# Matmul order in the GLA chunk-state, GLA output and retention output stages

A Trainium2 kernel in Tile, reviewed for correctness before it was run.

## The reference

~~~python
import math
import jax, jax.numpy as jnp
from jax import lax
import numpy as np
D_MODEL = 1024
BATCH = 1
SEQ = 256
DEPTH = 2
N_HEADS = 4
BRANCH_W = D_MODEL // 2
N_BRANCH = 3
GLA_DK = D_MODEL // 16
GLA_DV = BRANCH_W // N_HEADS
GLA_RANK = 16
GLA_TAU = 16.0
GLA_CHUNK = 64
RET_DK = D_MODEL // 16
RET_DV = BRANCH_W // N_HEADS
RET_CHUNK = 128
RET_ROPE_BASE = 10000.0
DIL_HD = BRANCH_W // N_HEADS
DIL_GROUPS = ((128, 1), (512, 4), (2048, 16))
N_DIL = len(DIL_GROUPS)
ROPE_THETA = 500000.0
ROPE_DIMS = DIL_HD // 4
D_FF = -(-8 * D_MODEL // (3 * 256)) * 256
ALPHA = (2 * DEPTH) ** 0.25
BETA = (8 * DEPTH) ** -0.25
IN_WIDTHS = (N_HEADS * GLA_DK, N_HEADS * GLA_DK, BRANCH_W, BRANCH_W, GLA_RANK,
             N_HEADS * RET_DK, N_HEADS * RET_DK, BRANCH_W, BRANCH_W,
             N_DIL * BRANCH_W, N_DIL * BRANCH_W, N_DIL * BRANCH_W,
             N_BRANCH * D_MODEL)
D_IN = sum(IN_WIDTHS)
IN_SPLITS = tuple(int(s) for s in np.cumsum(IN_WIDTHS)[:-1])
kernel_name = 'hybrid_gated_gla_retention_dilated_attn'
F32 = jnp.float32
def _layer_norm(x, g, b, eps=1e-5):
    xf = x.astype(F32)
    mu = jnp.mean(xf, axis=-1, keepdims=True)
    var = jnp.mean(jnp.square(xf - mu), axis=-1, keepdims=True)
    return ((xf - mu) * lax.rsqrt(var + eps) * g.astype(F32) + b.astype(F32)).astype(x.dtype)
def _head_rms_norm(o, g, eps=1e-6):
    B, S, H, D = o.shape
    y = o * lax.rsqrt(jnp.mean(jnp.square(o), axis=-1, keepdims=True) + eps)
    return (y * g.astype(F32).reshape(H, D)).reshape(B, S, H * D)
def _head_group_norm(o, g, eps=1e-5):
    B, S, H, D = o.shape
    mu = jnp.mean(o, axis=-1, keepdims=True)
    var = jnp.mean(jnp.square(o - mu), axis=-1, keepdims=True)
    y = (o - mu) * lax.rsqrt(var + eps)
    return (y * g.astype(F32).reshape(H, D)).reshape(B, S, H * D)
def _rotary(x, pos, n_rot, base):
    half = n_rot // 2
    inv = base ** (-jnp.arange(half, dtype=F32) * 2.0 / n_rot)
    ang = pos[:, None] * inv[None, :]
    cos = jnp.cos(ang)[None, :, None, :]
    sin = jnp.sin(ang)[None, :, None, :]
    xf = x.astype(F32)
    x1 = xf[..., :half]
    x2 = xf[..., half:n_rot]
    return jnp.concatenate([x1 * cos - x2 * sin, x2 * cos + x1 * sin, xf[..., n_rot:]], axis=-1)
def _gla_chunked(q, k, v, log_a):
    B, S, H, DK = q.shape
    DV = v.shape[-1]
    C = GLA_CHUNK
    N = S // C
    q = q.astype(F32).reshape(B, N, C, H, DK) * (DK ** -0.5)
    k = k.astype(F32).reshape(B, N, C, H, DK)
    v = v.astype(F32).reshape(B, N, C, H, DV)
    b = jnp.cumsum(log_a.astype(F32).reshape(B, N, C, H, DK), axis=2)
    b_last = b[:, :, -1:]
    q_s = q * jnp.exp(b)
    k_s = k * jnp.exp(-b)
    causal = jnp.tril(jnp.ones((C, C), dtype=bool))
    att = jnp.where(causal, jnp.einsum('bnihd,bnjhd->bnhij', q_s, k_s), 0.0)
    o_intra = jnp.einsum('bnhij,bnjhe->bnihe', att, v)
    kv = jnp.einsum('bnjhd,bnjhe->bnhde', k * jnp.exp(b_last - b), v)
    decay = jnp.exp(b_last[:, :, 0])
    def step(state, inp):
        dec, kv_n = inp
        return dec[..., None] * state + kv_n, state
    s0 = jnp.zeros((B, H, DK, DV), F32)
    _, s_prev = lax.scan(step, s0, (jnp.moveaxis(decay, 1, 0), jnp.moveaxis(kv, 1, 0)))
    s_prev = jnp.moveaxis(s_prev, 0, 1)
    o_inter = jnp.einsum('bnihd,bnhde->bnihe', q_s, s_prev)
    return (o_intra + o_inter).reshape(B, S, H, DV)
def _retention_chunked(q, k, v):
    B, S, H, DK = q.shape
    DV = v.shape[-1]
    C = RET_CHUNK
    N = S // C
    log_g = jnp.log1p(-jnp.exp2(-5.0 - jnp.arange(H, dtype=F32)))
    q = q.astype(F32).reshape(B, N, C, H, DK)
    k = k.astype(F32).reshape(B, N, C, H, DK) * (DK ** -0.5)
    v = v.astype(F32).reshape(B, N, C, H, DV)
    idx = jnp.arange(C, dtype=F32)
    diff = idx[:, None] - idx[None, :]
    dmat = jnp.where(diff >= 0, jnp.exp(jnp.maximum(diff, 0.0)[None] * log_g[:, None, None]), 0.0)
    att = jnp.einsum('bnihd,bnjhd->bnhij', q, k) * dmat
    o_intra = jnp.einsum('bnhij,bnjhe->bnihe', att, v)
    q_dec = q * jnp.exp((idx + 1.0)[:, None] * log_g[None, :])[:, :, None]
    k_dec = k * jnp.exp((C - 1.0 - idx)[:, None] * log_g[None, :])[:, :, None]
    kv = jnp.einsum('bnjhd,bnjhe->bnhde', k_dec, v)
    chunk_decay = jnp.exp(C * log_g)[:, None, None]
    def step(state, kv_n):
        return chunk_decay * state + kv_n, state
    s0 = jnp.zeros((B, H, DK, DV), F32)
    _, s_prev = lax.scan(step, s0, jnp.moveaxis(kv, 1, 0))
    s_prev = jnp.moveaxis(s_prev, 0, 1)
    o_inter = jnp.einsum('bnihd,bnhde->bnihe', q_dec, s_prev)
    return (o_intra + o_inter).reshape(B, S, H, DV)
def _dilated_window_attention(q, k, v, window, dilation):
    B, S, H, D = q.shape
    span = window // dilation
    n = S // dilation
    nb = -(-n // span)
    n_pad = nb * span
    def strided(t):
        t = t.astype(F32).reshape(B, n, dilation, H, D)
        return jnp.pad(t, ((0, 0), (0, n_pad - n), (0, 0), (0, 0), (0, 0)))
    def band(t):
        tp = jnp.pad(t, ((0, 0), (span, 0), (0, 0), (0, 0), (0, 0))).reshape(B, nb + 1, span, dilation, H, D)
        return jnp.concatenate([tp[:, :-1], tp[:, 1:]], axis=2)
    qb = strided(q).reshape(B, nb, span, dilation, H, D)
    kb = band(strided(k))
    vb = band(strided(v))
    s = jnp.einsum('bnichd,bnjchd->bnchij', qb, kb) * (D ** -0.5)
    i = jnp.arange(span)[:, None]
    j = jnp.arange(2 * span)[None, :]
    dist = i + span - j
    key_idx = jnp.arange(nb)[:, None, None] * span + j[None] - span
    mask = (dist >= 0)[None] & (dist <= span)[None] & (key_idx >= 0)
    s = jnp.where(mask[None, :, None, None], s, -jnp.inf)
    m = jnp.max(s, axis=-1)
    p = jnp.exp(s - m[..., None])
    den = jnp.sum(p, axis=-1)
    o = jnp.einsum('bnchij,bnjchd->bnichd', p, vb) / jnp.moveaxis(den, -1, 2)[..., None]
    lse = jnp.moveaxis(m + jnp.log(den), -1, 2)
    o = o.reshape(B, n_pad, dilation, H, D)[:, :n].reshape(B, S, H, D)
    lse = lse.reshape(B, n_pad, dilation, H)[:, :n].reshape(B, S, H)
    return o, lse
def _mixer(x, w_in, w_gla_a2, b_gla_a, gla_norm_g, ret_norm_g, w_branch, b_gate, w_out):
    B, S, _ = x.shape
    pos = jnp.arange(S, dtype=F32)
    proj = x @ w_in
    (gq, gk, gv, gr, ga, rq, rk, rv, rg, dq, dk, dv, gate) = jnp.split(proj, IN_SPLITS, axis=-1)
    log_a = jax.nn.log_sigmoid((ga @ w_gla_a2 + b_gla_a).astype(F32)) / GLA_TAU
    o_a = _gla_chunked(gq.reshape(B, S, N_HEADS, GLA_DK), gk.reshape(B, S, N_HEADS, GLA_DK),
                       gv.reshape(B, S, N_HEADS, GLA_DV), log_a.reshape(B, S, N_HEADS, GLA_DK))
    o_a = _head_rms_norm(o_a, gla_norm_g) * jax.nn.silu(gr.astype(F32))
    q_r = _rotary(rq.reshape(B, S, N_HEADS, RET_DK), pos, RET_DK, RET_ROPE_BASE)
    k_r = _rotary(rk.reshape(B, S, N_HEADS, RET_DK), pos, RET_DK, RET_ROPE_BASE)
    o_b = _retention_chunked(q_r, k_r, rv.reshape(B, S, N_HEADS, RET_DV))
    o_b = _head_group_norm(o_b, ret_norm_g) * jax.nn.silu(rg.astype(F32))
    dq = dq.reshape(B, S, N_DIL, N_HEADS, DIL_HD)
    dk = dk.reshape(B, S, N_DIL, N_HEADS, DIL_HD)
    dv = dv.reshape(B, S, N_DIL, N_HEADS, DIL_HD)
    outs = []
    lses = []
    for g, (window, dilation) in enumerate(DIL_GROUPS):
        qg = _rotary(dq[:, :, g], pos, ROPE_DIMS, ROPE_THETA)
        kg = _rotary(dk[:, :, g], pos, ROPE_DIMS, ROPE_THETA)
        o_g, lse_g = _dilated_window_attention(qg, kg, dv[:, :, g], window, dilation)
        outs.append(o_g)
        lses.append(lse_g)
    wts = jax.nn.softmax(jnp.stack(lses, axis=0), axis=0)
    o_c = jnp.sum(wts[..., None] * jnp.stack(outs, axis=0), axis=0).reshape(B, S, BRANCH_W)
    y_a = o_a.astype(x.dtype) @ w_branch[0]
    y_b = o_b.astype(x.dtype) @ w_branch[1]
    y_c = o_c.astype(x.dtype) @ w_branch[2]
    gates = jax.nn.sigmoid((gate + b_gate).astype(F32)).reshape(B, S, N_BRANCH, D_MODEL).astype(x.dtype)
    merged = gates[:, :, 0] * y_a + gates[:, :, 1] * y_b + gates[:, :, 2] * y_c
    return merged @ w_out
def _swiglu(x, w_gate, w_up, w_down):
    return (jax.nn.silu(x @ w_gate) * (x @ w_up)) @ w_down
def setup_inputs(seed: int = 0) -> dict:
    key = jax.random.key(seed)
    ks = jax.random.split(key, 16)
    nrm = jax.random.normal
    return {
        'x': nrm(ks[0], (BATCH, SEQ, D_MODEL), F32),
        'w_in': nrm(ks[1], (DEPTH, D_MODEL, D_IN), F32) * D_MODEL ** -0.5,
        'w_gla_a2': nrm(ks[2], (DEPTH, GLA_RANK, N_HEADS * GLA_DK), F32) * GLA_RANK ** -0.5,
        'b_gla_a': 0.1 * nrm(ks[3], (DEPTH, N_HEADS * GLA_DK), F32),
        'gla_norm_g': 1.0 + 0.02 * nrm(ks[4], (DEPTH, BRANCH_W), F32),
        'ret_norm_g': 1.0 + 0.02 * nrm(ks[5], (DEPTH, BRANCH_W), F32),
        'w_branch': nrm(ks[6], (DEPTH, N_BRANCH, BRANCH_W, D_MODEL), F32) * BRANCH_W ** -0.5,
        'b_gate': 0.02 * nrm(ks[7], (DEPTH, N_BRANCH * D_MODEL), F32),
        'w_out': nrm(ks[8], (DEPTH, D_MODEL, D_MODEL), F32) * (D_MODEL ** -0.5 * BETA),
        'ln1_g': 1.0 + 0.02 * nrm(ks[9], (DEPTH, D_MODEL), F32),
        'ln1_b': 0.02 * nrm(ks[10], (DEPTH, D_MODEL), F32),
        'w_ffn_gate': nrm(ks[11], (DEPTH, D_MODEL, D_FF), F32) * D_MODEL ** -0.5,
        'w_ffn_up': nrm(ks[12], (DEPTH, D_MODEL, D_FF), F32) * D_MODEL ** -0.5,
        'w_ffn_down': nrm(ks[13], (DEPTH, D_FF, D_MODEL), F32) * (D_FF ** -0.5 * BETA),
        'ln2_g': 1.0 + 0.02 * nrm(ks[14], (DEPTH, D_MODEL), F32),
        'ln2_b': 0.02 * nrm(ks[15], (DEPTH, D_MODEL), F32),
    }
def reference(x, w_in, w_gla_a2, b_gla_a, gla_norm_g, ret_norm_g, w_branch, b_gate, w_out,
              ln1_g, ln1_b, w_ffn_gate, w_ffn_up, w_ffn_down, ln2_g, ln2_b):
    for l in range(DEPTH):
        h = _mixer(x, w_in[l], w_gla_a2[l], b_gla_a[l], gla_norm_g[l], ret_norm_g[l],
                   w_branch[l], b_gate[l], w_out[l])
        x = _layer_norm(ALPHA * x + h, ln1_g[l], ln1_b[l])
        f = _swiglu(x, w_ffn_gate[l], w_ffn_up[l], w_ffn_down[l])
        x = _layer_norm(ALPHA * x + f, ln2_g[l], ln2_b[l])
    return x
_drawn_inputs = setup_inputs
def setup_inputs(seed=0):
    import zlib
    import numpy as np
    out = dict(_drawn_inputs(seed))
    spreads = {}
    factors = {'w_gla_a2': 3.372, 'b_gla_a': 8.0, 'gla_norm_g': 8.0, 'ret_norm_g': 8.0, 'b_gate': 8.0}
    for name, (base, spread) in spreads.items():
        noise = np.random.default_rng([zlib.crc32(name.encode()), seed]).standard_normal(out[name].shape)
        drawn = base * np.exp(spread * noise) if base else spread * noise
        out[name] = __import__('jax').numpy.asarray(drawn.astype(out[name].dtype))
    for name, factor in factors.items():
        out[name] = (out[name] * factor).astype(out[name].dtype)
    return out
~~~

## The kernel before

This version passed the check below.

Parts that the change does not touch are left out, as marked.

~~~python
import math
from contextlib import ExitStack
import concourse.bass as bass
import concourse.tile as tile
from concourse import mybir
from concourse._compat import with_exitstack
F32 = mybir.dt.float32
F32R = mybir.dt.float32r
U32 = mybir.dt.uint32
AF = mybir.ActivationFunctionType
OP = mybir.AluOpType
AX = mybir.AxisListType
D = 1024
S = 256
L = 2
H = 4
FF = 2816
KT = D // 128
NPAIR = (FF - 512) // 256
ALPHA = (2 * L) ** 0.25
SCALE = 128 ** -0.5
NEG = -3.0e38
DIL = ((128, 1), (512, 4), (2048, 16))
NR = 24
N4 = 7
N2 = 10
STAGE = 6
AHEAD = 12
HOP = 150
OWN = 125
LAG = 2500
MARGIN = 2400
SHORT = 300
WARM = 7
READY = 500
CALM = 500
BACKLOG = 2500
SWITCH = 1500
SWAP = [(i + 16) % 32 for i in range(32)]
UNITS = 60 + 36 + 8 + 8 + 4 + 6 * NPAIR
COLS = {}
# ... lines 42 to 46 left out
NCONST = _n
@with_exitstack
def trunk(ctx: ExitStack, tc: tile.TileContext, wst, xt_in, x_in, cst, tri, pcol, wga, wa2, lnp, out):
    nc = tc.nc
    sb = ctx.enter_context(tc.tile_pool(name="sb", bufs=1))
    dram = ctx.enter_context(tc.tile_pool(name="dram", bufs=1, space=bass.MemoryType.DRAM))
    psp = ctx.enter_context(tc.tile_pool(name="ps", bufs=1, space=bass.MemoryType.PSUM))
    def T(shape, tag, bufs=1, dt=F32):
        return sb.tile(shape, dt, tag=tag, name=tag, bufs=bufs)
# ... lines 56 to 61 left out
    def when(log, ap, e):
        name, a, b = span(ap)
        return max([t + (e != "P" and OWN if by == e else HOP) for x, y, t, by in log.get(name, ()) if x < b and a < y], default=0.0)
    def note(log, ap, t, e):
        name, a, b = span(ap)
# ... lines 67 to 72 left out
    def issue(e, out, ins, ns, after=0):
        t = max([clk[e]] + [when(written, a, e) for a in ins] +
                [when(w, a, None if e == "D" else e) - (OWN if e in "AVG" else 0) + (1000 if e == "D" else 0)
                 for w in (written, used) for a in out])
        clk[e] = t + ns
        for a in out:
            note(written, a, t + ns + after, e if not after else "D")
        for a in ins:
            note(used, a, t + ns, e)
    class Timed:
        def __init__(self, engine, key, rate, fixed):
            self.engine, self.key, self.rate, self.fixed = engine, key, rate, fixed
        def __getattr__(self, op):
            f = getattr(self.engine, op)
            def call(*a, **k):
                aps = [v for v in (*a, *k.values()) if hasattr(v, "tensor")]
                out = [k["out"]] if "out" in k else [aps[0]]
                ins = [v for v in aps if v is not out[0]]
                if "accum_out" in k:
# ... lines 92 to 100 left out
    V = Timed(nc.vector, "V", 1.04, 65)
    A = Timed(nc.scalar, "A", 0.833, 110)
    G = Timed(nc.gpsimd, "G", 2.1, 450)
    act = A.activation
    stt = V.scalar_tensor_tensor
    ts = V.tensor_scalar
    def mm(out, lhsT, rhs, **k):
        issue("P", [out], [lhsT, rhs], size(out) * (4 if lhsT.dtype == F32 else 1) / 2.4 + 3)
        return nc.tensor.matmul(out, lhsT, rhs, **k)
    def transpose(out, in_):
        issue("P", [out], [in_], size(out) * 2 / 2.4 + 3)
        return nc.tensor.transpose(out, in_, ident)
    def dma(queue, out, in_, rows=128):
        issue("D", [out], [in_], size(out) * rows * 4 / 350, LAG if queue is nc.scalar else 2200)
        return queue.dma_start(out, in_)
    def settle(*aps, margin=MARGIN):
        while any(when(written, a, "P") + margin > clk["P"] for a in aps):
            yield
    class Blocks:
        def __init__(self, pool, n, cols, tag, dt=F32):
            self.free = [pool.tile([128, cols], dt, tag=f"{tag}{i}", name=f"{tag}{i}") for i in range(n)]
# ... lines 122 to 134 left out
    R = Blocks(sb, NR, 1024, "r", F32R)
    F4 = Blocks(sb, N4, 1040, "f4")
    F2 = Blocks(sb, N2, 512, "f2")
    PM = Blocks(psp, 3, 512, "pm")
    PS = Blocks(psp, 5, 512, "px")
    state = {"dma": 0, "made": 0, "whole": 0, "calm": False, "touched": 0, "freed": 0, "cap": NR // 2}
    staged, parts = {}, {}
    total = L * UNITS
    def halves(u):
        return (slice(0, 512), slice(512, 1024)) if u == 0 else (slice(0, 1024),)
    def dma_next():
        u = state["dma"]
# ... lines 147 to 155 left out
    def make_hi():
# ... lines 157 to 163 left out
        for c in halves(u):
            if u == 0:
                start_split(c.start // 512)
            if clk["A"] > clk["V"] + SWITCH:
                V.tensor_copy(hi[:, c], src[:, c])
            else:
                act(hi[:, c], src[:, c], AF.Copy)
            if u == 0:
                stt(lo[:, c], src[:, c], 1.0, hi[:, c].bitcast(F32), op0=OP.mult, op1=OP.subtract)
        state["made"] += 1
    def make_lo():
        u = state["whole"]
        src = staged.pop(u)
        hi, lo = parts[u]
        for c in halves(u) if u else ():
            stt(lo[:, c], src[:, c], 1.0, hi[:, c].bitcast(F32), op0=OP.mult, op1=OP.subtract)
        state["whole"] += 1
        if state["dma"] < u + 1 + STAGE:
            dma_next()
    def touch(u):
        state["touched"] = max(state["touched"], u + 1)
        n = 0
        while state["whole"] <= u:
            if state["whole"] < state["made"]:
                make_lo()
            elif len(R.free) >= 2:
                make_hi()
            else:
                tick()
                n += 1
# ... lines 194 to 202 left out
    def tick():
# ... lines 204 to 208 left out
        need = state["touched"] + 2
        late = clk["P"] + (CALM if state["calm"] else BACKLOG)
        if state["whole"] < state["made"]:
            hi = parts[state["whole"]][0]
# ... lines 213 to 220 left out
    OT = {}
# ... lines 222 to 230 left out
    XH = T([128, KT, S], "xh", 1, F32R)
    XL = T([128, KT, S], "xl", 1, F32R)
    xts = [F2.main()[0] for _ in range(4)]
    PIECES = ((0, 1), (1, 2), (2, 4), (4, 6), (6, 8))
# ... lines 235 to 247 left out
    for _ in range(WARM):
        mm(idle[:, 0:128], zero[:, 0:128], zero[:, 0:128], start=True, stop=True)
    F2.put(zero)
    PS.put(idle)
# ... lines 252 to 259 left out
    C = T([128, NCONST], "cst")
    PC = T([128, L, 32], "pcol")
    WA2 = C[32:49, COLS["dilc"][0]:COLS["dils"][1]].rearrange("p (l c) -> p l c", l=L)
    edec = T([128, 8], "edec")
    scr = {g: dram.tile([S, 520], F32, tag=f"scr{g}", name=f"scr{g}") for g in (1, 2)}
    xres = T([128, 2, D], "xres")
    GH = T([128, L, KT * 16], "gah", 1, F32R)
    GL = T([128, L, KT * 16], "gal", 1, F32R)
    hcol = T([128, L, 32], "hcol")
    TRI = T([128, 256], "tri", 1, F32R)
    def start_rest():
# ... lines 271 to 280 left out
        WGA = wg[:, 0:L * KT * 16].rearrange("p (l c) -> p l c", l=L)
# ... lines 282 to 284 left out
        for t in range(2):
            for c in range(2):
                dma(nc.scalar, xres[:, t, c * 512:c * 512 + 512], x_in[t * 128:t * 128 + 128, c * 512:c * 512 + 512])
                yield
                yield
        yield from settle(PC, wg)
        act(TRI, wg[:, 256:512], AF.Copy)
        V.tensor_scalar_mul(hcol, PC, 0.5)
# ... lines 293 to 314 left out
    def tokens(v, tt, dl):
        return v[:, tt * 128:tt * 128 + 128] if dl == 1 else v.rearrange("p (i c) -> p c i", c=2)[:, tt, :]
    def b_unit(u, i, n, lh, ll, tt, ps, dl=1):
        hi, lo = touch(u)
        for j in range(2):
            k = 2 * i + j
            a, b = tokens(lh(k), tt, dl), tokens(ll(k), tt, dl)
            wh, wl = hi[:, j * 512:j * 512 + 512], lo[:, j * 512:j * 512 + 512]
            mm(ps, a, wh, start=(k == 0), stop=False)
            mm(ps, a, wl, start=False, stop=False)
            mm(ps, b, wh, start=False, stop=(k == 2 * n - 1))
    def b_group(units, lh, ll, tt, ps, dl=1, last=False):
        n = len(units)
        for i, u in enumerate(units):
# ... lines 329 to 333 left out
    def a_pair(units, rh, rl, ps):
        n = len(units)
        for a in range(2):
            for i, u in enumerate(units):
                hi, lo = touch(u)
                for j in range(4):
                    k = 4 * i + j
                    c0 = j * 256 + a * 128
                    o = ps[:, a * 256:a * 256 + 256]
                    mm(o, hi[:, c0:c0 + 128], rh(k), start=(i == 0 and j == 0), stop=False)
                    mm(o, hi[:, c0:c0 + 128], rl(k), start=False, stop=False)
                    mm(o, lo[:, c0:c0 + 128], rh(k), start=False, stop=(i == n - 1 and j == 3))
                if a == 1:
                    free(u)
# ... lines 348 to 358 left out
    def ln_rest(tt, st, gb, final):
# ... lines 360 to 378 left out
        for c in range(2):
            yield from settle(xres[:, tt, c * 512:c * 512 + 512], margin=SHORT)
            (pt,) = yield from PS.get()
            for j in range(4):
# ... lines 383 to 403 left out
    def dil_group(l, g, dblk, m, den, outs):
# ... lines 405 to 409 left out
        if whole:
            P = (yield from F2.get()) + (yield from F4.get())
            O = P[1]
        else:
            P = yield from F2.get(2)
            (O,) = yield from F4.get()
            O2 = O.rearrange("p (t c) -> p t c", t=2)
            st = O2[:, :, 512:520]
        yield from settle(qb, kb)
        for tt in range(2):
            nb = tt + 1 if whole else 1
            n = 128 * nb
            b = yield from PS.get(nb)
            per = H // nb
            nm = T([128, H], "nm", 2)
            mt = m[tt][:, 0, :] if whole else st[:, tt, 0:H]
            dt = den[tt][:, 0, :] if whole else st[:, tt, H:2 * H]
            for h in range(H):
                o = b[h // per][:, (h % per) * n:(h % per) * n + n]
                if whole:
                    mm(o, qT[:, h, tt * 128:tt * 128 + 128], kT[:, h, 0:n], start=True, stop=True)
                else:
                    mm(o, tokens(qT[:, h, :], tt, 2), tokens(kT[:, h, :], tt, 2), start=True, stop=True)
            for h in range(H):
                o = b[h // per][:, (h % per) * n:(h % per) * n + n]
                V.tensor_tensor_reduce(
                    out=P[tt][:, h * n:h * n + n], in0=o, in1=mk[:, tt * 128:tt * 128 + n] if whole else mk,
                    op0=OP.add, op1=OP.max, scale=1.0, scalar=NEG, accum_out=mt[:, h:h + 1])
            PS.put(*b)
# ... lines 439 to 443 left out
        F4.put(qb, kb)
        for tt in (1, 0) if whole else (0, 1):
            nb = tt + 1 if whole else 1
            pts = []
            for i in range(nb):
                yield from settle(P[tt])
                (pt,) = yield from PS.get()
                for j in range(4):
# ... lines 452 to 454 left out
                if (tt + i) % 2:
                    act(s, pt, AF.Copy)
                else:
                    V.tensor_copy(s, pt)
                PS.put(pt)
# ... lines 460 to 463 left out
            vd = dblk[g, 2]
            yield from settle(vd, *pts)
            (po,) = yield from PS.get()
            for h in range(H):
                for kt in range(nb):
                    c = h * nb + kt
                    v0 = (kt if whole else tt) * 512 + h * 128
                    mm(po[:, h * 128:h * 128 + 128], pts[c // 4][:, (c % 4) * 128:(c % 4) * 128 + 128],
                       vd[:, v0:v0 + 128], start=(kt == 0), stop=(kt == nb - 1))
            F2.put(*pts)
            if whole:
                act(O[:, tt * 512:tt * 512 + 512], po, AF.Copy)
            else:
                act(O2[:, tt, 0:512], po, AF.Copy)
            PS.put(po)
# ... lines 479 to 482 left out
        if not whole:
            yield from settle(scr[g])
            dma(nc.scalar, O2, scr[g].rearrange("(t p) d -> p t d", p=128))
        outs[g] = O
        done.add((l, "dil", g))
        if g == 2:
            yield from settle(outs[1], outs[2])
            for tt in range(2):
                dil_combine(tt, m, den, outs)
                yield
            yield from settle(outs[0])
            F4.put(outs[1], outs[2])
            yield from head_out(l, "oc", outs[0], None)
# ... lines 496 to 500 left out
        mg, dg = [m[tt][:, 0, :]], [den[tt][:, 0, :]]
        for g in (1, 2):
            mg.append(outs[g][:, tt * 520 + 512:tt * 520 + 516])
            dg.append(outs[g][:, tt * 520 + 516:tt * 520 + 520])
        V.tensor_max(mx, mg[0], mg[1])
        V.tensor_max(mx, mx, mg[2])
        for g in range(3):
            V.tensor_sub(e[:, g, :], mg[g], mx)
        act(e, e, AF.Exp, scale=SCALE)
        for g in range(3):
            V.tensor_mul(w[:, g, :], e[:, g, :], dg[g])
        V.tensor_add(z, w[:, 0, :], w[:, 1, :])
        V.tensor_add(z, z, w[:, 2, :])
        V.reciprocal(z, z)
        V.tensor_mul(e, e, z.unsqueeze(1).to_broadcast([128, 3, H]))
        c = [tt * 512 + h * 128 for h in range(H)]
        c1 = [tt * 520 + h * 128 for h in range(H)]
        o = [outs[0][:, c[h]:c[h] + 128] for h in range(H)]
        for h in range(H):
            act(o[h], o[h], AF.Copy, scale=e[:, 0, h:h + 1])
        for g in (1, 2):
            for h in range(H):
                stt(o[h], outs[g][:, c1[h]:c1[h] + 128], e[:, g, h:h + 1], o[h], op0=OP.mult, op1=OP.add)
    def gla_gates(l, E):
        (pg,) = yield from PS.get()
        for k in range(KT):
            o = pg[0:16, 0:S]
            gh, gl = GH[:, l, k * 16:k * 16 + 16], GL[:, l, k * 16:k * 16 + 16]
            mm(o, gh, xh(k), start=(k == 0), stop=False)
            mm(o, gh, xl(k), start=False, stop=False)
            mm(o, gl, xh(k), start=False, stop=(k == KT - 1))
        V.tensor_copy(gaT[0:16, :], pg[0:16, 0:S])
        PS.put(pg)
        yield from settle(gaT)
        la, sp, *es = yield from F2.get(5)
        for n, b in zip(("pos", "neg", "suf"), es):
            E[n] = b
        (pz,) = yield from PS.get()
        for tt in range(2):
            mm(pz[:, tt * 256:tt * 256 + 256], gaT[:, tt * 128:tt * 128 + 128], WA2[:, l, :], start=True, stop=True)
        nc.scalar.preload_act_table_set("natural_log_exp_and_others")
        clk["A"] += 1300
        act(sp, pz, AF.Abs)
        act(sp, sp, AF.Exp, scale=-1.0)
        act(sp, sp, AF.Ln, bias=one)
        stt(la, pz, 0.0, sp, op0=OP.min, op1=OP.subtract)
        PS.put(pz)
        (lr,) = yield from R.get()
        act(lr[:, 0:512], la, AF.Copy)
        stt(lr[:, 512:1024], la, 1.0, lr[:, 0:512].bitcast(F32), op0=OP.mult, op1=OP.subtract)
        yield from settle(lr)
        for tt in range(2):
            (pb,) = yield from PS.get()
            c = slice(tt * 256, tt * 256 + 256)
            for i in range(2):
                for j in range(2):
                    r = lr[:, j * 512 + tt * 256:j * 512 + tt * 256 + 256]
                    mm(pb[:, i * 256:i * 256 + 256], TRI[:, i * 128:i * 128 + 128], r, start=(j == 0), stop=(j == 1))
            act(E["pos"][:, c], pb[:, 0:256], AF.Exp)
            act(E["neg"][:, c], pb[:, 0:256], AF.Exp, scale=-1.0)
            act(E["suf"][:, c], pb[:, 256:512], AF.Exp)
            PS.put(pb)
            yield
        (pd,) = yield from PS.get()
        for tt in range(2):
            for pr in range(2):
                mm(pd[:, pr * 4 + tt * 2:pr * 4 + tt * 2 + 2], la[:, tt * 256 + pr * 128:tt * 256 + pr * 128 + 128],
                   cs("chm"), start=True, stop=True)
        act(edec, pd[:, 0:8], AF.Exp)
        PS.put(pd)
        F2.put(la, sp)
        R.put(lr)
        done.add((l, "gates"))
    def gla_all(l, E, pss, vb, sg):
        yield from until((l, "gates"))
        (qkb,) = yield from F4.get()
        (kdb,) = yield from F2.get()
        qk = qkb[:, 0:1024].rearrange("p (j t) -> p j t", j=4)
        attz = []
        for tt in range(2):
            yield from until((l, "gqk", tt))
            ps = pss.pop(tt)
            qs, az = yield from F2.get(2)
            attz.append(az)
            G.memset(az, 0.0)
            c = slice(tt * 256, tt * 256 + 256)
            stt(qs[:, 0:256], ps[:, 0:256], 0.125, E["pos"][:, c], op0=OP.mult, op1=OP.mult)
            V.tensor_mul(qs[:, 256:512], ps[:, 256:512], E["neg"][:, c])
            V.tensor_mul(kdb[:, c], ps[:, 256:512], E["suf"][:, c])
            PM.put(ps)
            yield from settle(qs)
            (pt,) = yield from PS.get()
            for j in range(4):
                transpose(pt[:, j * 128:j * 128 + 128], qs[:, j * 128:j * 128 + 128])
            act(qk[:, :, tt * 128:tt * 128 + 128], pt.rearrange("p (j t) -> p j t", j=4), AF.Copy)
            PS.put(pt)
            F2.put(qs)
            yield from settle(qkb)
            pa = yield from PS.get(2)
            for h in range(H):
                r0 = (h % 2) * 64
                c = (h // 2) * 128
                mm(pa[h % 2][:, c:c + 128], qk[r0:r0 + 64, 2 + h // 2, tt * 128:tt * 128 + 128],
                   qk[r0:r0 + 64, h // 2, tt * 128:tt * 128 + 128], start=True, stop=True)
            for e in range(2):
                V.copy_predicated(az[:, e * 256:e * 256 + 256].rearrange("p (h t) -> p h t", h=2),
                                          cs("cmask").bitcast(U32).unsqueeze(1).to_broadcast([128, 2, 128]),
                                          pa[e][:, 0:256].rearrange("p (h t) -> p h t", h=2))
            PS.put(*pa)
        F2.put(*[E[n] for n in ("pos", "neg", "suf")])
        yield from until((l, "gv", 0), (l, "gv", 1))
        val = vb[0][:, 0:1024].rearrange("p (t c) -> p t c", t=2)
        sblk = yield from F2.get(2)
        Ss = {n: sblk[n // 2][:, (n % 2) * 256:(n % 2) * 256 + 256].rearrange("p (r c) -> p r c", r=2)
              for n in range(1, 4)}
        for n in range(3):
            tt, r0 = n // 2, (n % 2) * 64
            yield from settle(kdb, vb[0])
            (pk,) = yield from PS.get()
            for pr in range(2):
                mm(pk[:, pr * 256:pr * 256 + 256],
                   kdb[r0:r0 + 64, tt * 256 + pr * 128:tt * 256 + pr * 128 + 128],
                   val[r0:r0 + 64, tt, pr * 256:pr * 256 + 256], start=True, stop=True)
            s = Ss[n + 1]
            for e in range(2):
                q0 = e * 64
                both = pk.rearrange("p (r c) -> p r c", r=2)[q0:q0 + 64, :, e * 128:e * 128 + 128]
                if n == 0:
                    act(s[q0:q0 + 64], both, AF.Copy)
                for pr in range(2):
                    src = pk[q0:q0 + 64, pr * 256 + e * 128:pr * 256 + e * 128 + 128]
                    if n:
                        stt(s[q0:q0 + 64, pr, :], Ss[n][q0:q0 + 64, pr, :],
                            edec[q0:q0 + 64, pr * 4 + n:pr * 4 + n + 1], src, op0=OP.mult, op1=OP.add)
            PS.put(pk)
            yield
        F2.put(kdb)
        yield from settle(*sblk)
        for tt in range(2):
            po = yield from PS.get(2)
            oh = [po[h % 2][:, (h // 2) * 128:(h // 2) * 128 + 128] for h in range(H)]
            for h in range(H):
                o = oh[h]
                a0 = ((h % 2) * 2 + h // 2) * 128
                mm(o, attz[tt][:, a0:a0 + 128], val[:, tt, h * 128:h * 128 + 128], start=True, stop=True,
                   skip_group_check=True)
                for c in range(2):
                    n = 2 * tt + c
                    if n == 0:
                        continue
                    r0 = (h % 2) * 64
                    mm(o[c * 64:c * 64 + 64, :], qk[r0:r0 + 64, h // 2, n * 64:n * 64 + 64],
                       Ss[n][r0:r0 + 64, h // 2, :], start=False, stop=True, skip_group_check=True)
            ss = T([128, H], "gss", 2)
            jk = T([128, 128], "junk")
            for h in range(H):
                act(jk, oh[h], AF.Square, accum_out=ss[:, h:h + 1])
            ts(ss, ss, 1.0 / 128, 1e-6, op0=OP.mult, op1=OP.add)
            rs = T([128, H], "grs", 2)
            G.tensor_tensor(rs, ss, half, op=OP.pow)
            for h in range(H):
                g = sg[:, tt * 512 + h * 128:tt * 512 + h * 128 + 128]
                stt(g, oh[h], rs[:, h:h + 1], g, op0=OP.mult, op1=OP.mult)
            PS.put(*po)
            F2.put(attz[tt])
            yield
        F4.put(qkb, vb[0])
        F2.put(*sblk)
        yield from settle(sg)
        yield from head_out(l, "oa", sg, 24)
    def ret_all(l, pss, vb, sg):
        yield from until((l, "rqk", 0))
        (qkb,) = yield from F4.get()
        (db,) = yield from F2.get()
        qk = qkb[:, 0:1024].rearrange("p (j t) -> p j t", j=4)
        kd = db[:, 0:256]
        qd = db[:, 256:512].rearrange("p (j t) -> p j t", j=2)
        ats = []
        for tt in range(2):
            yield from until((l, "rqk", tt))
            ps = pss.pop(tt)
            p8 = ps.rearrange("p (h d) -> p h d", h=8)
            b1, b2 = yield from F2.get(2)
            rot = b1.rearrange("p (h d) -> p h d", h=8)
            t2 = b2.rearrange("p (h d) -> p h d", h=8)
            ct = cs("retc")[:, tt * 64:tt * 64 + 64].unsqueeze(1)
            sn = cs("rets")[:, tt * 64:tt * 64 + 64].unsqueeze(1)
            V.tensor_mul(rot, p8, ct.to_broadcast([128, 8, 64]))
            V.tensor_mul(t2[:, :, 0:32], p8[:, :, 32:64], sn[:, :, 0:32].to_broadcast([128, 8, 32]))
            V.tensor_mul(t2[:, :, 32:64], p8[:, :, 0:32], sn[:, :, 32:64].to_broadcast([128, 8, 32]))
            PM.put(ps)
            V.tensor_add(rot, rot, t2)
            if tt == 0:
                V.tensor_mul(kd.rearrange("p (h d) -> p h d", h=H), rot[:, 4:8, :],
                                     cs("kdec").unsqueeze(2).to_broadcast([128, H, 64]))
            else:
                V.tensor_mul(t2[:, 0:4, :], rot[:, 0:4, :],
                                     cs("qdec").unsqueeze(2).to_broadcast([128, H, 64]))
            yield from settle(b1, b2)
            (pt,) = yield from PS.get()
            for j in range(4):
                transpose(pt[:, j * 128:j * 128 + 128], b1[:, j * 128:j * 128 + 128])
            act(qk[:, :, tt * 128:tt * 128 + 128], pt.rearrange("p (j t) -> p j t", j=4), AF.Copy)
            if tt == 1:
                (pt2,) = yield from PS.get()
                for j in range(2):
                    transpose(pt2[:, j * 128:j * 128 + 128], b2[:, j * 128:j * 128 + 128])
                act(qd, pt2[:, 0:256].rearrange("p (j t) -> p j t", j=2), AF.Copy)
                PS.put(pt2)
            PS.put(pt)
            F2.put(b1, b2)
            yield from settle(qkb)
            pa = yield from PS.get(2)
            for h in range(H):
                r0 = (h % 2) * 64
                c = (h // 2) * 128
                mm(pa[h % 2][:, c:c + 128], qk[r0:r0 + 64, 2 + h // 2, tt * 128:tt * 128 + 128],
                   qk[r0:r0 + 64, h // 2, tt * 128:tt * 128 + 128], start=True, stop=True)
            (at,) = yield from F2.get()
            for e in range(2):
                c = slice(e * 256, e * 256 + 256)
                V.tensor_mul(at[:, c], pa[e][:, 0:256], cs("dmat")[:, c])
            PS.put(*pa)
            ats.append(at)
        F4.put(qkb)
        yield from until((l, "rv", 0), (l, "rv", 1))
        val = vb[0][:, 0:1024].rearrange("p (t c) -> p t c", t=2)
        yield from settle(db, vb[0])
        (pk,) = yield from PS.get()
        for pr in range(2):
            mm(pk[:, pr * 256:pr * 256 + 256], kd[:, pr * 128:pr * 128 + 128], val[:, 0, pr * 256:pr * 256 + 256],
               start=True, stop=True)
        (sblk,) = yield from F2.get()
        s = sblk[:, 0:256].rearrange("p (r c) -> p r c", r=2)
        for e in range(2):
            q0 = e * 64
            act(s[q0:q0 + 64, :, :], pk.rearrange("p (r c) -> p r c", r=2)[q0:q0 + 64, :, e * 128:e * 128 + 128], AF.Copy)
        PS.put(pk)
        for tt in range(2):
            yield from settle(sblk, ats[tt], vb[0])
            po = yield from PS.get(2)
            oh = [po[h % 2][:, (h // 2) * 128:(h // 2) * 128 + 128] for h in range(H)]
            for h in range(H):
                o = oh[h]
                a0 = ((h % 2) * 2 + h // 2) * 128
                r0 = (h % 2) * 64
                mm(o, ats[tt][:, a0:a0 + 128], val[:, tt, h * 128:h * 128 + 128], start=True, stop=(tt == 0))
                if tt:
                    mm(o, qd[r0:r0 + 64, h // 2, :], s[r0:r0 + 64, h // 2, :], start=False, stop=True)
            st = T([128, H, 6], "rst", 2)
            mv = T([128, H, 2], "rmv", 2)
            for h in range(H):
                V.bn_stats(st[:, h, :], oh[h])
            for h in range(H):
                V.bn_aggr(mv[:, h, :], st[:, h, :])
            ve = T([128, H], "rve", 2)
            ts(ve, mv[:, :, 1], 1e-5, None, op0=OP.add)
            rs = T([128, H], "rrs", 2)
            G.tensor_tensor(rs, ve, half, op=OP.pow)
            on = ats[tt]
            for h in range(H):
                ts(on[:, h * 128:h * 128 + 128], oh[h], mv[:, h, 0:1], rs[:, h:h + 1],
                   op0=OP.subtract, op1=OP.mult)
            PS.put(*po)
            g = sg[:, tt * 512:tt * 512 + 512]
            V.tensor_mul(g, g, on)
            F2.put(on)
            yield
        F4.put(vb[0])
        F2.put(db, sblk)
        yield from settle(sg)
        yield from head_out(l, "ob", sg, 28)
    def head_out(l, key, o, col):
        OH, OL = OT[l, key] = yield from R.get(2)
        for hp in range(2):
            (pt,) = yield from PS.get()
            for e in range(2):
                for tt in range(2):
                    c = tt * 512 + (2 * hp + e) * 128
                    transpose(pt[:, e * 256 + tt * 128:e * 256 + tt * 128 + 128], o[:, c:c + 128])
            if col is None:
                oh = OH[:, hp * 512:hp * 512 + 512]
                act(oh, pt, AF.Copy)
                stt(OL[:, hp * 512:hp * 512 + 512], pt, 1.0, oh.bitcast(F32), op0=OP.mult, op1=OP.subtract)
            else:
                for e in range(2):
                    h = 2 * hp + e
                    oh = OH[:, h * 256:h * 256 + 256]
                    g = hcol[:, l, col + h:col + h + 1]
                    act(oh, pt[:, e * 256:e * 256 + 256], AF.Copy, scale=g)
                    stt(OL[:, h * 256:h * 256 + 256], pt[:, e * 256:e * 256 + 256], g, oh.bitcast(F32),
                        op0=OP.mult, op1=OP.subtract)
            PS.put(pt)
            yield
        F4.put(o)
        done.add((l, key))
    for l in range(L):
        m = [T([128, 3, H], f"m{t}") for t in range(2)]
        den = [T([128, 3, H], f"den{t}") for t in range(2)]
        state["cap"] = NR // 2
        douts = {}
        dblk = {}
        def chunk(dl=1, frees=True):
            us = take(4)
            for tt in range(2):
                ps = PM.main()[0]
                b_group(us, xh, xl, tt, ps, dl, tt == 1 and frees)
                yield tt, ps
                tick()
        def value(g, tt, ps):
            if (g, 2) not in dblk:
                dblk[g, 2] = F4.main()[0]
            act(dblk[g, 2][:, tt * 512:tt * 512 + 512], ps, AF.Copy)
            PM.put(ps)
            done.add((l, "vd", g, tt))
        sgs = {}
        def gate(b, tt, ps, pool=PM):
            if b not in sgs:
                sgs[b] = F4.main()[0]
            o = sgs[b][:, tt * 512:tt * 512 + 512]
            act(o, ps, AF.Tanh, scale=0.5)
            stt(o, o, 1.0, ps, op0=OP.add, op1=OP.mult)
            pool.put(ps)
        us = take(8)
        if l == 0:
            pss = [PM.main(2), PS.main(2)]
            for i in range(4):
                for w in range(2):
                    for tt in range(2):
                        b_unit(us[2 * i + w], i, 4, xh, xl, tt, pss[w][tt])
                        tick()
                    free(us[2 * i + w])
            F2.put(*xts)
            spawn(start_rest())
            for tt in range(2):
                value(0, tt, pss[0][tt])
                gate(0, tt, pss[1][tt], PS)
        else:
            for tt in range(2):
                pss = PM.main(2)
                for i in range(4):
                    for w in range(2):
                        b_unit(us[2 * i + w], i, 4, xh, xl, tt, pss[w])
                        if tt:
                            free(us[2 * i + w])
                        if i < 3 or w == 0:
                            tick()
                value(0, tt, pss[0])
                gate(0, tt, pss[1])
                tick()
        for g in range(3):
            if g:
                for tt, ps in chunk(2):
                    value(g, tt, ps)
            for which in range(2):
                for hp in range(2):
                    us = take(2)
                    ps = PM.main()[0]
                    a_pair(us, xh, xl, ps)
                    if hp == 0:
                        dblk[g, which] = F4.main()[0]
                    spawn(dil_rot(ps, dblk[g, which][:, hp * 512:hp * 512 + 512]))
                    if which and hp:
                        spawn(dil_group(l, g, dblk, m, den, douts))
                    tick()
        state["cap"] = (NR - 6) // 2
        E = {}
# ... lines 868 to 870 left out
        for pre, fn in (("g", lambda a, b: gla_all(l, E, a, b, sgs[0])),
                        ("r", lambda a, b: ret_all(l, a, b, sgs[1]))):
            pss = {}
            vb = []
            for tt, ps in chunk():
                pss[tt] = ps
                done.add((l, pre + "qk", tt))
                if tt == 0:
                    spawn(fn(pss, vb))
            for tt, ps in chunk():
                if not vb:
                    vb.append(F4.main()[0])
                act(vb[0][:, tt * 512:tt * 512 + 512], ps, AF.Copy)
                PM.put(ps)
                done.add((l, pre + "v", tt))
        state["cap"] = (NR - 10) // 2
        MM = []
        for d in range(4):
# ... lines 889 to 902 left out
            for br, key in ((2, "oc"), (0, "oa"), (1, "ob")):
                await_((l, key))
                OH, OL = OT[l, key]
# ... lines 906 to 908 left out
                if br == 2:
                    stt(mg, tg[br], 1.0, ps, op0=OP.add, op1=OP.mult)
                else:
                    stt(tg[br], tg[br], 1.0, ps, op0=OP.add, op1=OP.mult)
                    V.tensor_add(mg, mg, tg[br])
# ... lines 914 to 928 left out
        for tt in range(2):
            st = T([128, 2, 6], "lnst", 2)
            for c in range(2):
# ... lines 932 to 937 left out
                if c == 1:
                    spawn(ln_rest(tt, st, ln1, False))
                tick()
                state["calm"] = False
        R.put(*MM[0], *MM[1])
        state["cap"] = (NR - 5) // 2
# ... lines 944 to 949 left out
        def ffn_b(tt, pg, pu, ht):
# ... lines 951 to 954 left out
            PM.put(pg, pu)
            yield from settle(hb)
            (pt,) = yield from PS.get()
            for j in range(4):
# ... lines 959 to 977 left out
        def down(u, ht, j, tt, first, last, cc=(0, 1)):
# ... lines 979 to 981 left out
            for c in cc:
                o = acc[tt, c]
                wh, wl = hi[:, c * 512:c * 512 + 512], lo[:, c * 512:c * 512 + 512]
                mm(o, a, wh, start=first, stop=False)
                mm(o, a, wl, start=False, stop=False)
                mm(o, b, wh, start=False, stop=last)
        def down_pair(ht, first):
            us = take(2)
            for j in range(2):
                for tt in range(2):
                    down(us[j], ht, j, tt, first and j == 0, False)
                    tick()
                free(us[j])
            R.put(ht)
        pend = []
        for p in range(NPAIR):
# ... lines 998 to 1014 left out
            if p == 0:
                await_((l, "hb", 0), (l, "hb", 1))
                banks = PS.main(4)
                for tt in range(2):
                    for c in range(2):
                        acc[tt, c] = banks[tt * 2 + c]
                down_pair(hb[0], True)
                down_pair(hb[1], False)
            elif p < NPAIR - 2:
                down_pair(pend.pop(0), False)
        last_us = take(2 * len(pend))
        final = l == L - 1
        for tt in range(2):
            st = T([128, 2, 6], "lnst", 2)
            for cc in ((0,), (1,)) if tt else ((0, 1),):
                for i, u in enumerate(last_us):
                    state["calm"] = i > 2 and 1 in cc
                    down(u, pend[i // 2], i % 2, tt, False, i == len(last_us) - 1, cc)
                    if cc == (1,):
                        free(u)
# ... lines 1035 to 1040 left out
            tick()
            state["calm"] = False
        R.put(*pend)
    while side:
        tick()
def _constants(np):
# ... lines 1047 to 1071 left out
    put("dilc", np.tile(a.transpose(2, 1, 0).reshape(32, S), (4, 1)))
    put("dils", np.tile(b.transpose(2, 1, 0).reshape(32, S), (4, 1)))
# ... lines 1074 to 1141 left out
def kernel(x, w_in, w_gla_a2, b_gla_a, gla_norm_g, ret_norm_g, w_branch, b_gate, w_out,
# ... lines 1143 to 1165 left out
    }
    nc = bacc.Bacc("TRN2", target_bir_lowering=False, num_devices=1)
    args = [nc.dram_tensor(f"in_{k}_dram", v.shape, F32, kind="ExternalInput").ap() for k, v in arrays.items()]
    out = nc.dram_tensor("out_0_dram", (S, D), F32, kind="ExternalOutput").ap()
# ... lines 1170 to 1175 left out
~~~

## The change

The change reorders the small matmuls of the GLA and retention branches so that neighbours on the tensor engine use different 64-row halves of the array and different PSUM banks, and can overlap. The three GLA chunk products take three PSUM banks at once and are issued alternating between row halves before the state recurrence reads them. In both output stages the four full-height intra-chunk matmuls go first, and the 64-row inter-chunk matmuls follow in alternating pairs that accumulate onto them.

~~~diff
--- before.py
+++ after.py
@@ -612,16 +612,19 @@
         val = vb[0][:, 0:1024].rearrange("p (t c) -> p t c", t=2)
         sblk = yield from F2.get(2)
         Ss = {n: sblk[n // 2][:, (n % 2) * 256:(n % 2) * 256 + 256].rearrange("p (r c) -> p r c", r=2)
               for n in range(1, 4)}
+        yield from settle(kdb, vb[0])
+        pks = yield from PS.get(3)
+        for tt in range(2):
+            for pr in range(2):
+                for n in (0, 1) if tt == 0 else (2,):
+                    r0 = (n % 2) * 64
+                    mm(pks[n][:, pr * 256:pr * 256 + 256],
+                       kdb[r0:r0 + 64, tt * 256 + pr * 128:tt * 256 + pr * 128 + 128],
+                       val[r0:r0 + 64, tt, pr * 256:pr * 256 + 256], start=True, stop=True)
         for n in range(3):
-            tt, r0 = n // 2, (n % 2) * 64
-            yield from settle(kdb, vb[0])
-            (pk,) = yield from PS.get()
-            for pr in range(2):
-                mm(pk[:, pr * 256:pr * 256 + 256],
-                   kdb[r0:r0 + 64, tt * 256 + pr * 128:tt * 256 + pr * 128 + 128],
-                   val[r0:r0 + 64, tt, pr * 256:pr * 256 + 256], start=True, stop=True)
+            pk = pks[n]
             s = Ss[n + 1]
             for e in range(2):
                 q0 = e * 64
                 both = pk.rearrange("p (r c) -> p r c", r=2)[q0:q0 + 64, :, e * 128:e * 128 + 128]
@@ -639,19 +642,18 @@
         for tt in range(2):
             po = yield from PS.get(2)
             oh = [po[h % 2][:, (h // 2) * 128:(h // 2) * 128 + 128] for h in range(H)]
             for h in range(H):
-                o = oh[h]
                 a0 = ((h % 2) * 2 + h // 2) * 128
-                mm(o, attz[tt][:, a0:a0 + 128], val[:, tt, h * 128:h * 128 + 128], start=True, stop=True,
+                mm(oh[h], attz[tt][:, a0:a0 + 128], val[:, tt, h * 128:h * 128 + 128], start=True, stop=True,
                    skip_group_check=True)
+            for r in range(2):
                 for c in range(2):
                     n = 2 * tt + c
-                    if n == 0:
-                        continue
-                    r0 = (h % 2) * 64
-                    mm(o[c * 64:c * 64 + 64, :], qk[r0:r0 + 64, h // 2, n * 64:n * 64 + 64],
-                       Ss[n][r0:r0 + 64, h // 2, :], start=False, stop=True, skip_group_check=True)
+                    for e in range(2) if n else ():
+                        r0 = e * 64
+                        mm(oh[2 * r + e][c * 64:c * 64 + 64, :], qk[r0:r0 + 64, r, n * 64:n * 64 + 64],
+                           Ss[n][r0:r0 + 64, r, :], start=False, stop=True, skip_group_check=True)
             ss = T([128, H], "gss", 2)
             jk = T([128, 128], "junk")
             for h in range(H):
                 act(jk, oh[h], AF.Square, accum_out=ss[:, h:h + 1])
@@ -740,14 +742,15 @@
             yield from settle(sblk, ats[tt], vb[0])
             po = yield from PS.get(2)
             oh = [po[h % 2][:, (h // 2) * 128:(h // 2) * 128 + 128] for h in range(H)]
             for h in range(H):
-                o = oh[h]
                 a0 = ((h % 2) * 2 + h // 2) * 128
+                mm(oh[h], ats[tt][:, a0:a0 + 128], val[:, tt, h * 128:h * 128 + 128], start=True, stop=True,
+                   skip_group_check=True)
+            for h in range(H) if tt else ():
                 r0 = (h % 2) * 64
-                mm(o, ats[tt][:, a0:a0 + 128], val[:, tt, h * 128:h * 128 + 128], start=True, stop=(tt == 0))
-                if tt:
-                    mm(o, qd[r0:r0 + 64, h // 2, :], s[r0:r0 + 64, h // 2, :], start=False, stop=True)
+                mm(oh[h], qd[r0:r0 + 64, h // 2, :], s[r0:r0 + 64, h // 2, :], start=False, stop=True,
+                   skip_group_check=True)
             st = T([128, H, 6], "rst", 2)
             mv = T([128, H, 2], "rmv", 2)
             for h in range(H):
                 V.bn_stats(st[:, h, :], oh[h])
~~~

## The check

The check is the build for the chip, then a run in the instruction-level simulator with its race detector on. The run must end, and the outputs must be finite and agree with the reference within bounds. The ways it can end:

A. it passes
B. a data race: two accesses to the same memory (SBUF, PSUM or DRAM) that nothing orders, a PSUM bank conflict among them
C. a semaphore race: a wait that different increments can meet, or an increment or clear that is not ordered with a wait and can change what the wait sees
D. deadlock or hang: instructions wait on each other for ever, whether the build finds the cycle, the simulator stops, or the run times out
E. NaN or inf turns up in an output or on the way
F. wrong values: finite, but they differ from the reference by more than the check allows
G. a read of memory that was never written or still holds another tile's data, or an access out of bounds
H. the build refuses the kernel: no space, an operand or instruction that the hardware rules do not allow, or a check of the builder such as low-precision accumulation
I. the chip stops the program with an error

## The review, before the run

**GLA chunk states.** `pks = yield from PS.get(3)` takes three of the five `px` banks.
- For n = 0, 1, 2 the new loop gives tt = 0, 0, 1 and r0 = 0, 64, 0, the same as the old `n // 2` and `(n % 2) * 64`.
- Each bank receives two single-matmul groups in columns 0–255 and 256–511. Nothing accumulates there, so the second `start=True` costs nothing.
- The recurrence still reads `pks[n]` in order n and uses `Ss[n]` after it was written. `tt` is no longer used in that loop.
- Adjacent matmuls on different row halves write different banks.

**Slots.** While waiting for three banks the generator holds no PS bank. Afterwards it returns one bank per trip and waits for nothing else. `ret_all` can hold two banks while it waits for an F2 block, and that leaves three. A cycle would need F2 exhausted as well. With GLA holding 5 F2 blocks (two `attz`, `kdb`, two `sblk`), retention 2 and one dilated group 2, one of ten is still free. The risk is small.

**Ordering.** The blocks are persistent tiles, so Tile orders every write and read. Accesses to one bank stay in the order of the code. The new e = 0 and e = 1 neighbours write `po[0]` and `po[1]`, so two row tiles do not meet in one bank.

**GLA output accumulation: the place that deserves the least trust.** `oh = [po[h % 2][:, (h // 2) * 128:...]]` puts heads 0 and 2 in `po[0]`, at columns 0–127 and 128–255. Heads 1 and 3 share `po[1]` in the same way. Each pair lies in one 2 KiB bank and on the same partitions.

The Trainium skill's PSUM page says that a matmul with the start flag clears the written bits of the whole bank over the quadrants it writes. A later non-start matmul overwrites wherever the bit is clear.

The old code finished head 0, including its `start=False` matmuls, before head 2 issued `start=True`. Clearing head 0's bits then did no harm, because the data stays. The new order on `po[0]` is:
1. Head 0 intra, `start=True`: writes columns 0–127 and sets their bits.
2. Head 2 intra, `start=True`: clears all bits of the bank on all four quadrants, then sets columns 128–255.
3. Head 0 inter, `start=False`: columns 0–127 have clear bits, so the product replaces the intra sum instead of adding to it.
4. Head 2 inter: its bits are set, so it adds correctly.

The same happens to head 1 in `po[1]`. With tt = 0 only n = 1 is issued, so tokens 64–127 of heads 0 and 1 lose `o_intra`. With tt = 1 both halves lose it. In all, 192 of 256 tokens on two of four heads are wrong. Nothing restores the sum before `act(jk, oh[h], AF.Square, ...)` and the `stt` read it.

**Retention output.** It has the same layout and the same fault. For tt = 1, heads 0 and 1 keep only `qd·s` and lose the intra-chunk term. With tt = 0 there is no second matmul, so those rows are right.

**No earlier stop.** `skip_group_check=True` on all of these matmuls removes the group check, so nothing refuses them. The overwritten results are finite. All memory read was written, including `attz`, which is zeroed by `G.memset(az, 0.0)`.

**Size of the error.** The intra-chunk term is a main part of the output. Normalisation then rescales the wrong vector, and norm gains near 8 carry it into `oa` and `ob`, the merge and layer 1. This is far beyond rounding.

**Also checked and safe.** The conditional `for` expressions parse as intended. Operand shapes and start partitions match the old code. Keywords pass through `mm`.

Chances: A 5%, B 1%, C 0.5%, D 2.5%, E 0.5%, F 88%, G 1%, H 1%, I 0.5%.

Forecast: F

## The result

The version gave wrong values.

~~~text
output 0 (1, 256, 1024): relative error 8.393e-01 (under 2e-2 is asked for); farthest at (0, 251, 361): -2.636141777038574 for 2.568784713745117
~~~

## The repair

A later version passed the same check. Against the failing version:

~~~diff
--- before.py
+++ after.py
@@ -638,19 +638,19 @@
             PS.put(pk)
             yield
         F2.put(kdb)
         yield from settle(*sblk)
         for tt in range(2):
             po = yield from PS.get(2)
             oh = [po[h % 2][:, (h // 2) * 128:(h // 2) * 128 + 128] for h in range(H)]
             for h in range(H):
                 a0 = ((h % 2) * 2 + h // 2) * 128
-                mm(oh[h], attz[tt][:, a0:a0 + 128], val[:, tt, h * 128:h * 128 + 128], start=True, stop=True,
+                mm(oh[h], attz[tt][:, a0:a0 + 128], val[:, tt, h * 128:h * 128 + 128], start=(h < 2), stop=True,
                    skip_group_check=True)
             for r in range(2):
                 for c in range(2):
                     n = 2 * tt + c
                     for e in range(2) if n else ():
                         r0 = e * 64
                         mm(oh[2 * r + e][c * 64:c * 64 + 64, :], qk[r0:r0 + 64, r, n * 64:n * 64 + 64],
                            Ss[n][r0:r0 + 64, r, :], start=False, stop=True, skip_group_check=True)
             ss = T([128, H], "gss", 2)
@@ -738,19 +738,19 @@
             q0 = e * 64
             act(s[q0:q0 + 64, :, :], pk.rearrange("p (r c) -> p r c", r=2)[q0:q0 + 64, :, e * 128:e * 128 + 128], AF.Copy)
         PS.put(pk)
         for tt in range(2):
             yield from settle(sblk, ats[tt], vb[0])
             po = yield from PS.get(2)
             oh = [po[h % 2][:, (h // 2) * 128:(h // 2) * 128 + 128] for h in range(H)]
             for h in range(H):
                 a0 = ((h % 2) * 2 + h // 2) * 128
-                mm(oh[h], ats[tt][:, a0:a0 + 128], val[:, tt, h * 128:h * 128 + 128], start=True, stop=True,
+                mm(oh[h], ats[tt][:, a0:a0 + 128], val[:, tt, h * 128:h * 128 + 128], start=(h < 2), stop=True,
                    skip_group_check=True)
             for h in range(H) if tt else ():
                 r0 = (h % 2) * 64
                 mm(oh[h], qd[r0:r0 + 64, h // 2, :], s[r0:r0 + 64, h // 2, :], start=False, stop=True,
                    skip_group_check=True)
             st = T([128, H, 6], "rst", 2)
             mv = T([128, H, 2], "rmv", 2)
             for h in range(H):
                 V.bn_stats(st[:, h, :], oh[h])
~~~

## Which parts matter

Each of these was run through the same check:

- only the part of the repair at lines 647 to 647 (from `mm(oh[h], attz[tt][:, a0:a0 + 128], val[:, tt, h * 128:h * 128 + 128],`) of the failing version: gave wrong values ("output 0 (1, 256, 1024): relative error 5.551e-01 (under 2e-2 is asked for); farthest at (0, 232, 406): 3.0445024967193604 for -1.1306160688400269")
- only the part of the repair at lines 747 to 747 (from `mm(oh[h], ats[tt][:, a0:a0 + 128], val[:, tt, h * 128:h * 128 + 128], `) of the failing version: gave wrong values ("output 0 (1, 256, 1024): relative error 7.307e-01 (under 2e-2 is asked for); farthest at (0, 104, 498): 4.094414234161377 for -0.5538368225097656")

## Why

**The fault.** In both output stages the intra-chunk loop issues `start=True` for all four heads before any `start=False` matmul runs.

The line `oh = [po[h % 2][:, (h // 2) * 128:(h // 2) * 128 + 128] for h in range(H)]` puts heads 0 and 2 in `po[0]`, at columns 0–127 and 128–255. It puts heads 1 and 3 in `po[1]` in the same way. Each pair shares one bank and all 128 partitions.

The Trainium skill's page "PSUM — Partial Sum Buffer" says that a starting matmul clears the written bits of the whole bank over the quadrants it writes, and leaves the data. A later matmul without the start flag adds where a bit is set and overwrites where it is clear.

The order of events in `po[0]`, for one trip of `tt`, is:
1. Head 0 intra, `start=True`: columns 0–127 hold the intra sum and their bits are set.
2. Head 2 intra, `start=True`: the bits of the whole bank are cleared, then those of columns 128–255 are set.
3. Head 0 inter, `start=False`: the bits of columns 0–127 are clear, so the inter product replaces the intra sum.
4. Head 2 inter, `start=False`: the bits of columns 128–255 are set, so it adds correctly.

In `po[1]`, head 1 loses its sum to head 3 in the same way.

The old code was safe with the same layout. It issued head 0's `start=False` matmuls before head 2 started, so the clearing came after head 0 was complete.

**What is lost.** In the GLA stage n = 0 has no inter matmul. With tt = 0 only n = 1 runs, on partitions 64–127. With tt = 1 both n = 2 and n = 3 run. Heads 0 and 1 therefore lose the intra term on tokens 64–255, which is 192 of 256. In the retention stage the second loop runs only for tt = 1, so heads 0 and 1 lose it on tokens 128–255. The remaining values are finite but wrong, and the normalisations rescale them. The check reported relative error 8.393e-01 where under 2e-2 is asked for.

**The repair.** `start=(h < 2)` appears in both stages. Heads 0 and 1 are the first in `po[0]` and `po[1]`, so each bank is cleared once per trip of `tt`. Heads 2 and 3 find the bits of their own columns clear, so they overwrite and set them without touching those of their neighbours. Every inter matmul then finds set bits and adds. This is the skill page's idiom for groups with disjoint columns in one bank, and it cures the sums rather than quieting the check.

Both lines are needed. With only the GLA line repaired, the retention fault left 5.551e-01. With only the retention line repaired, the GLA fault left 7.307e-01.

The other edits stay in the version that passed: the three-bank `pks` block, the alternating order of the inter matmuls, `stop=True` and `skip_group_check=True` in retention. None of them caused the failure.

**Not settled.** The sizes of the three errors are not derived here. The farthest tokens, 104 with the GLA fault alone and 232 with the retention fault alone, fit the ranges above, but one element each proves little. Whether the retention loop would have been refused without `skip_group_check=True` was not run.

## On a chip

Yes, it would do harm on a chip: heads 0 and 1 would silently lose their intra-chunk sums on the tokens named above, with no error raised. This rests on the skill's PSUM page, which reports, measured on trn2, that a second start in the same bank and quadrant makes the first group's next non-start matmul overwrite its partial sum.

## The review in hindsight

The review was right in letter and cause. The deciding step was to expand `oh` into banks and columns and then write out the new order on `po[0]`, down to "Head 0 inter, `start=False`: columns 0–127 have clear bits, so the product replaces the intra sum". It also found the same fault in the retention stage, and the partial runs confirm that both places fail on their own. It explained why the old order was safe with the same layout, and it cleared the `pks` block, which the passing version keeps.

At least one statement went further than anything shown. "`skip_group_check=True` on all of these matmuls removes the group check, so nothing refuses them" infers the flag's effect from its name. That the version built and ran agrees with it, but no run shows what the check would have said.

## What to carry to other kernels

When matmuls that accumulate in PSUM are reordered, list for each bank and quadrant the sequence of start flags and non-start matmuls. Disjoint columns do not protect a group, because a start clears the written bits of the whole bank on the quadrants it writes. If several groups are open in one bank and quadrant at once, one remedy on trn2 is to set the start flag only on the first matmul issued there and let the later groups overwrite their own disjoint columns; check that this first matmul writes every quadrant that the later groups write, since bits it does not clear may still be set from earlier use. When one loop pattern is changed in several stages, repair every copy: here each stage alone was enough to fail the check.
